# A change to a kernel

A Trainium2 kernel in Tile. Each change is traced through the code before it is run; then its result is given, and at the end why.

## The inputs

From the reference program:

~~~python
D_MODEL = 1024
BATCH = 1
SEQ = 256
DEPTH = 1
CHUNK = 64
Q_BLOCK = 128
MEM_LEN = 256
MEM_HEADS = 4
MEM_DIM = D_MODEL // MEM_HEADS
FOX_DIM = 64
FOX_W = D_MODEL // 4
FOX_HEADS = FOX_W // FOX_DIM
DIFF_QK_DIM = 32
DIFF_V_DIM = 2 * DIFF_QK_DIM
DIFF_W = D_MODEL // 4
DIFF_HEADS = DIFF_W // DIFF_V_DIM
HGRN_DIM = 128
HGRN_W = D_MODEL - FOX_W - DIFF_W
HGRN_HEADS = HGRN_W // HGRN_DIM
MIX_W = FOX_W + DIFF_W + HGRN_W
IN_SIZES = (FOX_W, FOX_W, FOX_W, FOX_HEADS, DIFF_W, DIFF_W, DIFF_W, HGRN_W, HGRN_W, HGRN_W, HGRN_W)
IN_W = sum(IN_SIZES)
N_EXPERTS = 16
N_GROUPS = 4
EXPERTS_PER_GROUP = N_EXPERTS // N_GROUPS
TOP_K = 2
EXPERT_FF = D_MODEL // 2
ALPHA = (2 * DEPTH) ** 0.25
BETA = (8 * DEPTH) ** -0.25
LN_EPS = 1e-5
kernel_name = 'hybrid_fox_diff_hgrn2_moe_encoder'
_drawn_inputs = setup_inputs
def setup_inputs(seed: int = 0) -> dict:
    key = jax.random.key(seed)
    ks = jax.random.split(key, 26)
    f32 = jnp.float32
    def nrm(k, shape, scale):
        return jax.random.normal(k, shape, f32) * scale
    d = D_MODEL
    return {
        'x': nrm(ks[0], (BATCH, SEQ, d), 1.0),
        'mem': nrm(ks[1], (BATCH, MEM_LEN, d), 1.0),
        'ln_in_g': 1.0 + nrm(ks[2], (d,), 0.02),
        'ln_in_b': nrm(ks[3], (d,), 0.02),
        'w_in': nrm(ks[4], (DEPTH, d, IN_W), d ** -0.5),
        'fox_fb': jax.random.uniform(ks[5], (DEPTH, FOX_HEADS), f32, 1.0, 3.0),
        'lam_q1': nrm(ks[6], (DEPTH, DIFF_QK_DIM), 0.1),
        'lam_k1': nrm(ks[7], (DEPTH, DIFF_QK_DIM), 0.1),
        'lam_q2': nrm(ks[8], (DEPTH, DIFF_QK_DIM), 0.1),
        'lam_k2': nrm(ks[9], (DEPTH, DIFF_QK_DIM), 0.1),
        'diff_norm_g': 1.0 + nrm(ks[10], (DEPTH, DIFF_V_DIM), 0.02),
        'hgrn_lb': nrm(ks[11], (DEPTH, HGRN_W), 0.1),
        'hgrn_norm_g': 1.0 + nrm(ks[12], (DEPTH, HGRN_DIM), 0.02),
        'w_out': nrm(ks[13], (DEPTH, MIX_W, d), BETA * MIX_W ** -0.5),
        'mem_wq': nrm(ks[14], (DEPTH, d, d), d ** -0.5),
        'mem_wk': nrm(ks[15], (DEPTH, d, d), d ** -0.5),
        'mem_wv': nrm(ks[16], (DEPTH, d, d), d ** -0.5),
        'mem_wo': nrm(ks[17], (DEPTH, d, d), BETA * d ** -0.5),
        'router_w': nrm(ks[18], (d, N_EXPERTS), d ** -0.5),
        'router_b': nrm(ks[19], (N_EXPERTS,), 0.01),
        'w1': nrm(ks[20], (DEPTH, N_EXPERTS, d, EXPERT_FF), d ** -0.5),
        'w3': nrm(ks[21], (DEPTH, N_EXPERTS, d, EXPERT_FF), d ** -0.5),
        'w2': nrm(ks[22], (DEPTH, N_EXPERTS, EXPERT_FF, d), BETA * EXPERT_FF ** -0.5),
        'ln_g': 1.0 + nrm(ks[23], (DEPTH, 3, d), 0.02),
        'ln_b': nrm(ks[24], (DEPTH, 3, d), 0.02),
    }
def setup_inputs(seed=0):
    import zlib
    import numpy as np
    out = dict(_drawn_inputs(seed))
    spreads = {}
    factors = {'lam_q1': 2.692,
     'lam_k1': 2.687,
     'lam_k2': 8.0,
     'diff_norm_g': 3.487,
     'hgrn_norm_g': 3.507}
    for name, (base, spread) in spreads.items():
        noise = np.random.default_rng([zlib.crc32(name.encode()), seed]).standard_normal(out[name].shape)
        drawn = base * np.exp(spread * noise) if base else spread * noise
        out[name] = jnp.asarray(drawn.astype(out[name].dtype))
    for name, factor in factors.items():
        out[name] = (out[name] * factor).astype(out[name].dtype)
    return out
~~~

## The kernel

This version passes the check below. Parts that the changes do not touch are left out, as marked.

~~~python
import math
from contextlib import ExitStack
import concourse.bass as bass
import concourse.tile as tile
from concourse import mybir
from concourse.masks import make_identity
from concourse._compat import with_exitstack
F32 = mybir.dt.float32
F32R = mybir.dt.float32r
BF = mybir.dt.bfloat16
I32 = mybir.dt.int32
AF = mybir.ActivationFunctionType
OP = mybir.AluOpType
AX = mybir.AxisListType
PSUM = bass.MemoryType.PSUM
P = 128
T = 256
D = 1024
KT = 8
NE = 16
FF = 512
CAP = 64
ALPHA = 2.0 ** 0.25
IALPHA = 1.0 / ALPHA
EPS = 1e-5
LAM_INIT = 0.2
NEG = -1e30
SLOT = 8 * 260
@with_exitstack
def encoder_kernel(
# ... lines 31 to 33 left out
    diff_norm_g, hgrn_norm_g, w_out, mem_wq, mem_wk, mem_wv, mem_wo,
    router_w, router_b, w1, w3, w2, ln_g, ln_b,
    out,
    dbg=None,
):
    nc = tc.nc
    V, S, G, TE = nc.vector, nc.scalar, nc.gpsimd, nc.tensor
    def tap(name, ap):
        if dbg is not None and name in dbg:
            nc.sync.dma_start(dbg[name], ap)
    x, mem, w_in, w_out = x[0], mem[0], w_in[0], w_out[0]
    mem_wq, mem_wk, mem_wv, mem_wo = mem_wq[0], mem_wk[0], mem_wv[0], mem_wo[0]
# ... lines 46 to 49 left out
    const = ctx.enter_context(tc.tile_pool(name="const", bufs=1))
    small = ctx.enter_context(tc.tile_pool(name="small", bufs=6))
    keep = ctx.enter_context(tc.tile_pool(name="keep", bufs=1))
    ringa = ctx.enter_context(tc.tile_pool(name="ringa", bufs=1))
    ps_ctx = ExitStack()
    pp_ = ps_ctx.enter_context(tc.tile_pool(name="pp", bufs=1, space=PSUM))
    pools = [None]
    ws = ctx.enter_context(tc.tile_pool(name="ws", bufs=1))
    xa = ctx.enter_context(tc.tile_pool(name="xa", bufs=1))
    mix_ctx = ExitStack()
    mix = mix_ctx.enter_context(tc.tile_pool(name="mix", bufs=1, side="right"))
    NA, NB_, NC_ = 3, 7, 6
    cnt = [0]
    class Ring:
        def __init__(self, slots):
            self.slots, self.pos = slots, 0
        def next(self, n=SLOT):
            pool, tag, bufs = self.slots[self.pos % len(self.slots)]
            self.pos += 1
            cnt[0] += 1
            return pool.tile([P, n], F32, tag=tag, name=f"w_{cnt[0]}", bufs=bufs)
    class Slots:
        def __init__(self, pool, tag, n, shape, dt=F32):
            self.pool, self.shape, self.dt = pool, shape, dt
            self.free = [f"{tag}{i}" for i in range(n)]
            self.held = {}
        def get(self, name):
            if not self.free:
                return None
            tag = self.free.pop(0)
            cnt[0] += 1
            t = self.pool.tile(self.shape, self.dt, tag=tag, name=f"{name}_{cnt[0]}", bufs=1)
            self.held[id(t)] = (tag, t)
            return t
        def need(self, name):
            while True:
                t = self.get(name)
                if t is not None:
                    return t
                yield "wait"
        def put(self, t):
            self.free.append(self.held.pop(id(t))[0])
    b1 = Slots(pp_, "b1", 2, [P, 512])
    b2 = Slots(pp_, "b2", 2, [P, 1024])
# ... lines 94 to 96 left out
    def t8(tag, dt=F32):
        cnt[0] += 1
        return xa.tile([P, KT, T], dt, tag=f"t8{tag}", name=f"t8{tag}_{cnt[0]}", bufs=1)
    def sm(shape, name, dt=F32):
        cnt[0] += 1
        return small.tile(shape, dt, tag=f"sm_{'_'.join(map(str, shape))}_{dt}", name=f"{name}_{cnt[0]}")
    def ps1(name):
        cnt[0] += 1
        return pools[0].tile([P, 512], F32, tag="p1", name=f"{name}_{cnt[0]}")
    xz = keep.tile([P, 2, D], F32, tag="xz", name="xz")
    mt = t8("A").rearrange("p k t -> p (k t)").rearrange("p (b c) -> p b c", b=2)
    for tb in range(2):
        nc.sync.dma_start(mt[:, tb, :], mem[tb * P:(tb + 1) * P, :])
    rows0 = []
    for i, a in enumerate((ln_in_g, ln_in_b)):
        rows0.append(x4.get(f"row{i}"))
        S.dma_start(rows0[i][0:1, :], a.unsqueeze(0))
    def load_w(src, c0, n, parts=1):
        t = ring.next()
        tv = t[:, :KT * n].rearrange("p (k n) -> p k n", k=KT)
        sv = src[:, c0:c0 + n].rearrange("(k p) n -> p k n", p=P)
        for i in range(parts):
            k = slice(i * KT // parts, (i + 1) * KT // parts)
            nc.sync.dma_start(tv[:, k, :], sv[:, k, :])
        return t, n
    S.preload_act_table_set("natural_log_exp_and_others")
    ident = const.tile([P, P], F32, tag="ident", name="ident")
    make_identity(nc, ident)
    gb0 = ws.tile([P, 2, D], F32, tag="act", name="gb0", bufs=1)
    for i in range(2):
        G.partition_broadcast(gb0[:, i, :], rows0[i][0:1, :])
        x4.put(rows0[i])
    identb = const.tile([P, P], BF, tag="identb", name="identb")
    make_identity(nc, identb)
    epsc = const.tile([P, 2], F32, tag="epsc", name="epsc")
    G.memset(epsc[:, 0:1], EPS)
    G.memset(epsc[:, 1:2], EPS * IALPHA * IALPHA)
    rowU = mix.tile([P, 2, P], F32, tag="rowU", name="rowU")
    G.memset(rowU, 1.0)
    G.affine_select(out=rowU[:, 0, :], in_=rowU[:, 0, :], compare_op=OP.is_ge, fill=0.0,
                    base=0, pattern=[[1, P]], channel_multiplier=-1)
    rowG = mix.tile([P, 2, P], F32, tag="rowG", name="rowG")
    G.memset(rowG, 8.0)
    G.affine_select(out=rowG[:, 1, :], in_=rowG[:, 1, :], compare_op=OP.is_gt, fill=0.0,
                    base=0, pattern=[[-1, P]], channel_multiplier=1)
    foxm = mix.tile([P, 2, 2, P], BF, tag="foxm", name="foxm")
    G.memset(foxm, 0.0)
    for i in range(2):
        G.affine_select(out=foxm[:, i, 1, :], in_=foxm[:, i, 1, :], compare_op=OP.is_ge,
                        fill=NEG, base=0, pattern=[[-1, P]], channel_multiplier=1)
    dfm = mix.tile([P, 3, P], BF, tag="dfm", name="dfm")
# ... lines 148 to 150 left out
    LEVELS = [128, 64, 32, 16, 8, 4, 2]
    lmask = {}
    for B in LEVELS[2:]:
        h = B // 2
        m = mix.tile([P, P // B, h], BF, tag=f"lm{B}", name=f"lm{B}")
        G.memset(m, 1.0)
        G.affine_select(out=m, in_=m, compare_op=OP.is_ge, fill=0.0, base=0,
                        pattern=[[-B, P // B], [0, h]], channel_multiplier=1)
        G.affine_select(out=m, in_=m, compare_op=OP.is_ge, fill=0.0, base=h - 1,
                        pattern=[[B, P // B], [0, h]], channel_multiplier=-1)
        lmask[B] = m.rearrange("p a b -> p (a b)")
    ones_seg = mix.tile([P, 8, 64], BF, tag="ones_seg", name="ones_seg")
    G.memset(ones_seg, 1.0)
    G.memset(ones_seg[:, :, 0:1], 0.0)
    strict = const.tile([P, 2, P], BF, tag="strict", name="strict")
    G.memset(strict, 1.0)
    G.affine_select(out=strict[:, 0, :], in_=strict[:, 0, :], compare_op=OP.is_gt, fill=0.0,
                    base=0, pattern=[[1, P]], channel_multiplier=-1)
    iota1 = const.tile([P, CAP], F32, tag="iota1", name="iota1")
    G.iota(iota1, pattern=[[1, CAP]], base=1, channel_multiplier=0,
           allow_small_or_imprecise_dtypes=True)
    grp16 = const.tile([P, NE], F32, tag="grp16", name="grp16")
    G.iota(grp16, pattern=[[1, 4], [0, 4]], base=0, channel_multiplier=0,
           allow_small_or_imprecise_dtypes=True)
    iota16 = const.tile([P, NE], F32, tag="iota16", name="iota16")
    G.iota(iota16, pattern=[[1, NE]], base=0, channel_multiplier=0,
           allow_small_or_imprecise_dtypes=True)
    def load_gb(ln, t):
        gb = t.rearrange("p (a d) -> p a d", a=2)
        for i, a in enumerate((ln_g, ln_b)):
            nc.sync.dma_start(gb[:, i, :], a[0, ln:ln + 1, :].to_broadcast([P, D]))
        return gb
    def rsqrt(dst, v, eps_ap, eps, n, beside=None):
        l = sm([P, n], "rs_l")
        S.activation(l, v, AF.Ln, bias=eps_ap)
        S.activation(dst, l, AF.Exp, scale=-0.5)
        if beside:
            beside()
        a = sm([P, n], "rs_a")
        V.scalar_tensor_tensor(a, v, eps, dst, op0=OP.add, op1=OP.mult)
        V.tensor_mul(a, a, dst)
        V.tensor_scalar(a, a, -0.5, 1.5, op0=OP.mult, op1=OP.add)
        V.tensor_mul(dst, dst, a)
    def ln_rows(dst, z, st, gb, eps_i, eps, then=None):
# ... lines 195 to 197 left out
        def first(half):
            c = slice(512 * half, 512 * half + 512)
            zc = z[half] if isinstance(z, list) else z[:, c]
            V.scalar_tensor_tensor(dst[:, c], zc, mv[:, 0:1], gb[:, 0, c], op0=OP.subtract, op1=OP.mult)
        rsqrt(r, mv[:, 1:2], epsc[:, eps_i:eps_i + 1], eps, 1, lambda: first(0))
        for half in range(2):
            c = slice(512 * half, 512 * half + 512)
            if half:
                first(1)
            V.scalar_tensor_tensor(dst[:, c], dst[:, c], r, gb[:, 1, c], op0=OP.mult, op1=OP.add)
            if then is not None:
                then(c)
            yield
    def do_split(full, a):
        hi, lo = a
        S.copy(hi, full)
        V.tensor_sub(lo, full, hi.bitcast(F32))
    def to_T(src, tb, a=None, full=None):
        c0, c1 = tb * P, (tb + 1) * P
        pss = []
        for half in range(2):
            ps = ps1("tr") if pools[0] else (yield from b1.need("tr"))
            for k in range(4):
                kt = 4 * half + k
                TE.transpose(ps[:, k * P:(k + 1) * P], src[:, kt * P:(kt + 1) * P], ident)
            pss.append(ps)
        yield
        for half, ps in enumerate(pss):
            k0, k1 = half * 4, half * 4 + 4
            i = ps.rearrange("p (k t) -> p k t", k=4)
            if full is None:
                do_split(i, [q[:, k0:k1, c0:c1] for q in a])
            elif half == 0:
                S.copy(full[:, k0:k1, c0:c1], i)
            else:
                V.tensor_copy(full[:, k0:k1, c0:c1], i)
            if not pools[0]:
                b1.put(ps)
    def split_w(j, half):
        t, n = j.w
        if half == 0:
            cnt[0] += 1
            j.ws = tuple(ws.tile([P, SLOT], F32R, tag=tag, name=f"{tag}_{cnt[0]}", bufs=2) for tag in ("wh", "wl"))
        sl = slice(half * 4 * n, (half + 1) * 4 * n)
        S.copy(j.ws[0][:, sl], t[:, sl])
        eng = G if f"{j.key}.{half}" in POOL_HALVES else V
        eng.tensor_sub(j.ws[1][:, sl], t[:, sl], j.ws[0][:, sl].bitcast(F32))
    def parts(j):
        return tuple(a[:, :KT * j.n].rearrange("p (k n) -> p k n", k=KT) for a in j.ws)
    def proj_a(o, w, cb, a):
        wh, wl = w
        ah, al = a
        c = slice(cb * P, (cb + 1) * P)
        for kt in range(KT):
            TE.matmul(o, wh[:, kt, c], ah[:, kt, :], start=(kt == 0), stop=False)
            TE.matmul(o, wh[:, kt, c], al[:, kt, :], start=False, stop=False)
        for kt in range(KT):
            TE.matmul(o, wl[:, kt, c], ah[:, kt, :], start=False, stop=(kt == KT - 1))
    def proj_b(o, w, tb, a, part=range(KT), first=True, last=True):
        wh, wl = w
        ah, al = a
        c = slice(tb * P, (tb + 1) * P)
        for n, kt in enumerate(part):
            TE.matmul(o, ah[:, kt, c], wh[:, kt, :], start=(first and n == 0), stop=False)
            TE.matmul(o, al[:, kt, c], wh[:, kt, :], start=False, stop=False)
        for n, kt in enumerate(part):
            TE.matmul(o, ah[:, kt, c], wl[:, kt, :], start=False, stop=(last and n == len(part) - 1))
    LOGEXP, SILU = "natural_log_exp_and_others", "silu_and_others"
    def preload(name):
        x = S.preload_act_table_set(name)
        if pools[0]:
            tc.keep_in_program_order(x)
    class Halves:
        def __init__(self, lo, hi):
            self.t = lo, hi
        def __getitem__(self, i):
            p, k, c = i
            if isinstance(k, int):
                return self.t[k // 4][p, k % 4, c]
            return self.t[k.start // 4][p, slice(k.start % 4, k.stop - k.start // 4 * 4), c]
    def act(dt=F32R):
        cnt[0] += 1
        return ws.tile([P, KT, T], dt, tag="act", name=f"act_{cnt[0]}", bufs=1)
    def act4(dt=F32R):
        cnt[0] += 1
        return ws.tile([P, 4, T], dt, tag="act4", name=f"act4_{cnt[0]}", bufs=2)
    def act_pair():
        return act(), Halves(act4(), act4())
    class Job:
        def __init__(self, name, src, c0, n, half, after=None):
            self.name, self.src, self.c0, self.n, self.half, self.after = name, src, c0, n, half, after
    WAIT = "wait"
    jobs, done, active = [], set(), []
    n_load, n_split, n_run = [0], [0], [0]
    AHEAD = NA
    def loads_ahead(n):
        while n_load[0] < min(n, len(jobs)):
            j = jobs[n_load[0]]
            j.w = load_w(j.src, j.c0, j.n, parts=2 if n_load[0] == 0 else 1)
            n_load[0] += 1
    def splits_ahead(n):
        while n_split[0] < min(n, 2 * len(jobs)):
            split_w(jobs[n_split[0] // 2], n_split[0] % 2)
            n_split[0] += 1
    def start(*gens):
        active.extend(gens)
    def tick():
        todo = list(active)
        while todo:
            blocked, moved = [], False
            for g in todo:
                n = len(active)
                try:
                    if next(g) == WAIT:
                        blocked.append(g)
                    else:
                        moved = True
                except StopIteration:
                    active.remove(g)
                    moved = True
                    n -= 1
                blocked += active[n:]
            todo = blocked if moved else []
    def run_half(half, beside=tick, first=False):
        i = n_run[0]
        j = jobs[i]
# ... lines 324 to 330 left out
        if half:
            j.after(j)
            done.add(j.name)
            n_run[0] += 1
    def run(n=1, extra=None, first=False):
        for _ in range(n):
            for half in range(2):
                run_half(half, first=first)
            if extra:
                extra()
    def drain():
        while active:
            tick()
    def begin(g):
        next(g)
        start(g)
    def finish(g):
        for _ in g:
            pass
    def until(*names):
        while not all(n in done for n in names):
            yield WAIT
    def rows2(t):
        return t.rearrange("p k t -> p (k t)").rearrange("p (b c) -> p b c", b=2)
    def job_a(name, src, c0, a, evac):
        def half(j, cb):
            if cb == 0:
                j.ps = bj.get(name)
            proj_a(j.ps[:, cb * T:(cb + 1) * T], parts(j), cb, a)
        def after(j):
            evac(j.ps.rearrange("p (a t) -> p a t", a=2))
            bj.put(j.ps)
        jobs.append(Job(name, src, c0, 256, half, after))
    def job_b(name, src, c0, a, evac):
        def half(j, tb):
            if tb == 0:
                j.ps = bj.get(name)
            proj_b(j.ps[:, tb * 256:(tb + 1) * 256], parts(j), tb, a)
        def after(j):
            evac(j.ps.rearrange("p (a t) -> p a t", a=2))
            bj.put(j.ps)
        jobs.append(Job(name, src, c0, 256, half, after))
    def to(op, dst):
        return lambda ps: op(dst, ps)
    def silu(dst, src):
        S.activation(dst, src, AF.Silu)
# ... lines 377 to 379 left out
    hc = mix.tile([P, 4, T], F32, tag="hc", name="hc")
    fq = mix.tile([P, 2, T], F32, tag="fq", name="fq")
    fk = mix.tile([P, 2, T], F32, tag="fk", name="fk")
    fv = mix.tile([P, 2, 256], F32, tag="fv", name="fv")
    dq = mix.tile([P, 2, T], F32, tag="dq", name="dq")
    dk = mix.tile([P, 2, T], F32, tag="dk", name="dk")
    dv = mix.tile([P, 2, 256], F32, tag="dv", name="dv")
    lf = const.tile([P, 2, 4], F32, tag="lf", name="lf")
    h = keep.tile([P, 2, D], F32, tag="h", name="h")
    blk1 = mix.tile([P, P], F32, tag="blk1", name="blk1")
# ... lines 390 to 392 left out
    hold = {}
    def hq(): return hold["hq"]
    def hk(): return hold["hk"]
    def hv(): return rows2(hold["hvg"][:, 0:4, :])
    def hgs(): return rows2(hold["hvg"][:, 4:8, :])
    def bc(ap, n):
        return ap.to_broadcast(list(ap.shape[:-1]) + [n])
    def hf_chain(i, ps):
        t = yield from x4.need("hfe")
# ... lines 402 to 405 left out
        S.activation(e, psv, AF.Abs)
        S.activation(e, e, AF.Exp, scale=-1.0)
        S.activation(e, e, AF.Ln, bias=1.0)
        yield
        V.scalar_tensor_tensor(l, psv, 0.0, e, op0=OP.min, op1=OP.subtract)
        V.scalar_tensor_tensor(k, psv, -1.0, l, op0=OP.mult, op1=OP.add)
        b1.put(ps)
        S.activation(k, k, AF.Exp)
        V.tensor_tensor_scan(hc[:, 2 * i:2 * i + 2, :].rearrange("p a t -> p (a t)"),
                             ones_seg.rearrange("p a b -> p (a b)"),
                             l.rearrange("p a t -> p (a t)"), 0.0, op0=OP.mult, op1=OP.add)
        x4.put(t)
        done.add(f"hc{i}")
    def job_hf(i):
        def half(j, cb):
            if cb == 0:
                j.ps = b1.get("hf")
            proj_a(j.ps[:, cb * T:(cb + 1) * T], parts(j), cb, hT)
        def after(j):
            if i == 0:
                preload(LOGEXP)
            start(hf_chain(i, j.ps))
        jobs.append(Job(f"hf{i}", w_in, 2052 + 256 * i, 256, half, after))
    def job_fv():
        def half(j, tb):
            ps = bj.get("fv")
            proj_b(ps[:, :260], parts(j), tb, hT)
            j.pss = ([] if tb == 0 else j.pss) + [ps]
        def after(j):
            for tb, ps in enumerate(j.pss):
                V.tensor_add(lf[:, tb, :], ps[:, 256:260], fb)
                V.tensor_copy(fv[:, tb, :], ps[:, :256])
                bj.put(ps)
            fe = sm([P, 2, 4], "fe")
            S.activation(fe, lf, AF.Abs)
            S.activation(fe, fe, AF.Exp, scale=-1.0)
            S.activation(fe, fe, AF.Ln, bias=1.0)
            V.scalar_tensor_tensor(lf, lf, 0.0, fe, op0=OP.min, op1=OP.subtract)
        jobs.append(Job("fv", w_in, 512, 260, half, after))
    def job_hi(i):
        job_b(f"hi{i}", w_in, 2564 + 256 * i, hT,
              lambda ps: V.tensor_copy(hv()[:, :, 256 * i:256 * i + 256], ps))
    def job_hg(i):
        def half(j, tb):
            if tb == 0:
                j.ps = bj.get("hg")
            proj_b(j.ps[:, tb * 256:(tb + 1) * 256], parts(j), tb, hT)
        jobs.append(Job(f"hg{i}", w_in, 3076 + 256 * i, 256, half, lambda j: begin(hg_chain(i, j.ps))))
    def hg_chain(i, ps):
        e = hgs()[:, :, 256 * i:256 * i + 256]
        psv = ps.rearrange("p (a t) -> p a t", a=2)
        S.activation(e, psv, AF.Abs)
        S.activation(e, e, AF.Exp, scale=-1.0)
        S.activation(e, e, AF.Ln, bias=1.0)
        yield
        V.scalar_tensor_tensor(e, psv, 0.0, e, op0=OP.min, op1=OP.subtract)
        S.activation(e, e, AF.Exp)
        yield
        V.tensor_mul(e, e, psv)
        bj.put(ps)
    def job_hq(i):
        job_a(f"hq{i}", w_in, 1540 + 256 * i, hT, lambda ps: silu(hq()[:, 2 * i:2 * i + 2, :], ps))
    def job_mv(i):
        def evac(ps):
            if "mv" not in hold:
                hold["mv"] = rows2(t8("A"))
            V.tensor_copy(hold["mv"][:, :, 256 * i:256 * i + 256], ps)
        job_b(f"mv{i}", mem_wv, 256 * i, memT, evac)
    def job_mk(i):
        job_a(f"mk{i}", mem_wk, 256 * i, memT, to(S.copy, kT[:, 2 * i:2 * i + 2, :]))
    def job_mq(i):
        def evac(ps):
            if "qT" not in hold:
                hold["qT"] = t8("B")
            S.copy(hold["qT"][:, 2 * i:2 * i + 2, :], ps)
        job_a(f"mq{i}", mem_wq, 256 * i, h1T, evac)
    sts = {}
    def res_mm(ln, j, i, tb, a):
        proj_b(j.ps[:, :256], parts(j), tb, a)
    def res_out(ln, j, i, tb, ps=None):
        c = slice(256 * i, 256 * i + 256)
        if (ln, tb) not in sts:
            sts[ln, tb] = const.tile([P, 4, 6], F32, tag=f"st{ln}{tb}", name=f"st{ln}{tb}")
        V.scalar_tensor_tensor(xz[:, tb, c], j.ps[:, :256] if ps is None else ps, IALPHA, h[:, tb, c],
                               op0=OP.mult, op1=OP.add)
        V.bn_stats(sts[ln, tb][:, i, :], xz[:, tb, c])
    def job_res(ln, wsrc, i, a):
        def half(j, tb):
            if tb == 1:
                res_out(ln, j, i, 0)
                bj.put(j.ps)
            j.ps = bj.get(f"z{i}")
            res_mm(ln, j, i, tb, a)
        def after(j):
            res_out(ln, j, i, 1)
            bj.put(j.ps)
        jobs.append(Job(f"z{ln}{i}", wsrc, 256 * i, 256, half, after))
    yTs, h1T, at = [], [], []
    ORDER = ("mk0 mk1 mk2 hq0 hq1 hf0 hf1 dq dk dv fv fq fk hg0 hi0 hg1 hi1 mk3 mv0 "
# ... lines 505 to 507 left out
    for name in ORDER:
        if name == "fv":
            job_fv()
        elif name in ("dq", "dk", "fq", "fk"):
            c0 = {"dq": 772, "dk": 1028, "fq": 0, "fk": 256}[name]
            job_a(name, w_in, c0, hT, to(S.copy, {"dq": dq, "dk": dk, "fq": fq, "fk": fk}[name]))
        elif name == "dv":
            job_b(name, w_in, 1284, hT, to(V.tensor_copy, dv))
        else:
            makers[name[:2]](int(name[2]))
        jobs[-1].key = name
    POOL_HALVES = "mo2.1 mo3.1".split()
    loads_ahead(1)
    nc.sync.dma_start(xz[:, 0, :], x[0:P, :])
    loads_ahead(2)
    nc.sync.dma_start(xz[:, 1, :], x[P:2 * P, :])
    rw = const.tile([P, KT, NE], F32, tag="rw", name="rw")
    rb = const.tile([P, NE], F32, tag="rb", name="rb")
    fb = const.tile([P, 4], F32, tag="fb", name="fb")
    vc = const.tile([P, 2], F32, tag="vc", name="vc")
    lamv = const.tile([P, 4, 32], F32, tag="lamv", name="lamv")
    def small_loads():
        nc.sync.dma_start(fb, fox_fb.to_broadcast([P, 4]))
        for i, a in enumerate((lam_q1, lam_k1, lam_q2, lam_k2)):
            nc.sync.dma_start(lamv[:, i, :], a.to_broadcast([P, 32]))
        nc.sync.dma_start(vc[:, 0:1], hgrn_norm_g.rearrange("o p -> p o"))
        for i in range(2):
            nc.sync.dma_start(vc[64 * i:64 * i + 64, 1:2], diff_norm_g.rearrange("o p -> p o"))
        nc.sync.dma_start(rw, router_w.rearrange("(k p) e -> p k e", p=P))
        nc.sync.dma_start(rb, router_b.unsqueeze(0).to_broadcast([P, NE]))
    for tb in range(2):
        finish(to_T(mt[:, tb, :], tb, memT))
    def ln_in_chain(tb):
        st = sm([P, 2, 6], "st")
        for c in range(2):
            V.bn_stats(st[:, c, :], xz[:, tb, c * 512:(c + 1) * 512])
        yield
        yield from ln_rows(h[:, tb, :], xz[:, tb, :], st, gb0, 0, EPS)
        yield from to_T(h[:, tb, :], tb, hT)
# ... lines 547 to 555 left out
    A = hA[:, :1024].rearrange("p (n t) -> p n t", n=8)
    A01 = hA[:, 1024:1536].rearrange("p (n t) -> p n t", n=4)
    G.memset(hA[:, :1024], 0.0)
    def apply_level(sp, B):
        hB = B // 2
        o = hA[:, :1024].rearrange("p (n b x) -> p n b x", n=8, x=B)[:, :, :, hB:]
        i = sp.rearrange("p (n b x) -> p n b x", n=8, x=hB)
        if B >= 64:
            for b in range(P // B):
                r = slice(b * B, b * B + hB)
                V.tensor_copy(o[r, :, b, :], i[r, :, b, :])
        else:
            m = lmask[B].bitcast(mybir.dt.int16).unsqueeze(1).to_broadcast([P, 8, 64])
            V.copy_predicated(o, m.rearrange("p n (b x) -> p n b x", x=hB), i)
    def level_chain(B):
        X = yield from x4.need(f"X{B}")
# ... lines 572 to 618 left out
    def diag_chain():
        sp = yield from b2.need("Sd")
        kf, qf = (a.rearrange("p a t -> p (a t)") for a in (hk(), hq()))
        for n in range(8):
            c = slice(n * P, (n + 1) * P)
            TE.matmul(sp[:, c], kf[:, c], qf[:, c], start=True, stop=True)
        yield
        V.copy_predicated(A, identb.bitcast(mybir.dt.int16).unsqueeze(1).to_broadcast([P, 8, P]),
                          sp.rearrange("p (n t) -> p n t", n=8))
        b2.put(sp)
        levels_left.discard(0)
# ... lines 630 to 641 left out
        for tb in range(2):
# ... lines 643 to 653 left out
        S.activation(sq, po, AF.Square, scale=math.sqrt(1.0 / 128))
# ... lines 655 to 670 left out
        for tb in range(2):
# ... lines 672 to 677 left out
    def y_ready():
        yield from until("hq0", "hq1", "hg0", "hg1", "hf0", "hf1", "hi0", "hi1", "dq", "dk", "dv", "fq", "fk", "fv")
        if not yTs:
            yTs.extend((t8("B", F32R), t8("C", F32R)))
    def softmax_rows(ps_view, dst_view, nh, scale, name):
        mx = sm([P, nh], name + "mx")
        V.reduce_max(mx, ps_view, axis=AX.X)
        nm = sm([P, nh], name + "nm")
        V.tensor_scalar_mul(nm, mx, -scale)
        se = sm([P, nh], name + "se")
        for i in range(nh):
            S.activation(dst_view[:, i], ps_view[:, i], AF.Exp, scale=scale,
                         bias=nm[:, i:i + 1], accum_out=se[:, i:i + 1])
        return se
    def fox_chain():
        yield from until("fv", "fq", "fk")
        L = mix.tile([P, 4, 3, P], F32, tag="w6", name="L", bufs=1)
# ... lines 695 to 699 left out
        fP = mix.tile([P, 1536], F32, tag="fP", name="fP", bufs=1)
        pvs = []
        for tb in range(2):
# ... lines 703 to 748 left out
        PT = mix.tile([P, 1536], F32, tag="w6", name="PT", bufs=1)
        PT0 = PT[:, :1024].rearrange("p (h t) -> p h t", h=4)
        PT1 = PT[:, 1024:1536].rearrange("p (h t) -> p h t", h=4)
        for tb, sb in ((0, 0), (1, 0), (1, 1)):
# ... lines 753 to 764 left out
        for pr in range(2):
# ... lines 766 to 775 left out
    DSC = 32 ** -0.5
    dst = {}
    def diff_prep():
        dg8 = const.tile([P, 1], F32, tag="dg8", name="dg8")
        V.tensor_scalar_mul(dg8, vc[:, 1:2], 1.0 - LAM_INIT)
        V.tensor_mul(lamv[:, 0, :], lamv[:, 0, :], lamv[:, 1, :])
        V.tensor_mul(lamv[:, 1, :], lamv[:, 2, :], lamv[:, 3, :])
        ls = sm([P, 2], "ls")
        V.reduce_sum(ls, lamv[:, 0:2, :], axis=AX.X)
        S.activation(ls, ls, AF.Exp)
        lam = const.tile([P, 1], F32, tag="lam", name="lam")
        V.scalar_tensor_tensor(lam, ls[:, 0:1], LAM_INIT, ls[:, 1:2], op0=OP.add, op1=OP.subtract)
        dst["lam"], dst["g"] = lam, dg8
# ... lines 789 to 810 left out
        for tb in range(2):
# ... lines 812 to 814 left out
        for tb in range(2):
# ... lines 816 to 822 left out
        for tb in range(2):
            V.tensor_scalar(e[:, 1, cs[tb]], e[:, 1, cs[tb]], se[:, 1, tb:tb + 1], None, op0=OP.mult)
        for tb in range(2):
# ... lines 826 to 839 left out
        rows = slice(64 * hj, 64 * hj + 64)
# ... lines 841 to 864 left out
        S.activation(rs, rs, AF.Exp, scale=-0.5)
# ... lines 866 to 875 left out
    def diffs():
        yield from until("dq", "dk")
        diff_prep()
        for hd in range(4):
            start(diff_chain(hd))
            yield
            yield
# ... lines 883 to 887 left out
    rb_pool = ctx.enter_context(tc.tile_pool(name="ringb", bufs=1, side="right"))
    ering = Ring([(rb_pool, f"wb{i}", 1) for i in range(NB_ - 1)])
    gb1 = load_gb(0, rb_pool.tile([P, 2048], F32, tag=f"wb{NB_ - 1}", name="gb1", bufs=1))
    def load_chunk(e, i, r=None):
        tv = (r or ering).next(2048).rearrange("p (k n) -> p k n", k=4)
        if i < 4:
            src = (w1, w3)[i // 2][e, 512 * (i % 2):512 * (i % 2) + 512, :]
        else:
            src = w2[e, :, 512 * (i - 4):512 * (i - 4) + 512]
        nc.sync.dma_start(tv, src.rearrange("(k p) n -> p k n", p=P))
        return tv
    echunks = []
    for pr in range(NE // 2):
# ... lines 901 to 904 left out
    def expert_chunks(n):
        for _ in range(min(n, len(echunks) - n_chunk[0])):
            e, i = echunks[n_chunk[0]]
            experts[e // 2][e % 2][i] = load_chunk(e, i)
            n_chunk[0] += 1
    def expert_ahead(pr):
        expert_chunks(12 * (pr + 1) - n_chunk[0])
    EPSA = EPS * IALPHA * IALPHA
    LEAD = 8
    WARM = (4, 2, 2, 2, 6)
    def run_to(name, extra=None):
        while n_run[0] < len(ORDER) and ORDER[n_run[0]] != name:
            run(extra=extra)
    one_chunk = lambda: expert_chunks(1) if n_chunk[0] < NB_ - 1 else None
    def ln1_chain(tb):
        yield from ln_rows(h[:, tb, :], xz[:, tb, :], sts[0, tb], gb1, 1, EPSA)
        yield from to_T(h[:, tb, :], tb, h1T)
# ... lines 922 to 931 left out
        for tb in range(2):
# ... lines 933 to 967 left out
    def go(*heads):
        for hd in heads:
            next(mem[hd], None)
# ... lines 971 to 989 left out
    def part(n, hd):
        for tb in range(2):
            proj_b(js[n].ps[:, tb * 256:(tb + 1) * 256], parts(js[n]), tb, at, range(2 * hd, 2 * hd + 2),
                   hd == 0 and tb == 0, hd == 3 and tb == 1)
    go(0, 3, 1, 3)
    part(0, 0)
# ... lines 996 to 1005 left out
    finish(mem[3])
    ering.slots += [(xa, f"t8{t}", 1) for t in "FB"]
    expert_chunks(NB_ + 4 - n_chunk[0])
    splits_ahead(2 * i + 6)
    for tb in range(2):
# ... lines 1011 to 1014 left out
    for tb in range(2):
# ... lines 1016 to 1024 left out
    scores = const.tile([P, 2, NE], F32, tag="scores", name="scores")
    selb = const.tile([P, 2, NE], BF, tag="selb", name="selb")
    gate = const.tile([P, 2, NE], F32, tag="gate", name="gate")
    pos = const.tile([P, 2, NE], F32, tag="pos", name="pos")
    pgT = const.tile([P, 2, P], F32R, tag="pgT", name="pgT")
    poh = const.tile([P, 2, 2 * P], F32R, tag="poh", name="poh")
    gs8 = const.tile([P, 2, 8], F32, tag="gs8", name="gs8")
    V.memset(gs8, NEG)
    pp = pp_.tile([P, 1024], F32, tag="b20", name="pos", bufs=1)
    lgs = [pp_.tile([P, 1024], F32, tag="b21", name="lg", bufs=1)]
    def logits(tb, kts):
        lg = lgs[tb][:, :NE]
        for kt in kts:
            TE.matmul(lg, h2T[:, kt, tb * P:(tb + 1) * P], rw[:, kt, :], start=(kt == 0), stop=(kt == KT - 1))
    def route(tb):
        z = sm([P, NE], "z")
        S.activation(z, lgs[tb][:, :NE], AF.Exp, scale=-1.0)
        yield
        V.tensor_scalar_add(z, z, 1.0)
# ... lines 1044 to 1058 left out
        def top(src, n):
            m8 = sm([P, 8], "m8")
            i8 = sm([P, 8], "i8", mybir.dt.uint32)
            f8 = sm([P, 8], "f8")
            V.max(m8, src)
            yield
            V.max_index(i8, m8, src)
            yield
            V.tensor_copy(f8[:, 0:n], i8[:, 0:n])
            yield
            return f8
        f8 = yield from top(gs8[:, tb, :], 1)
        pen = sm([P, NE], "pen")
        V.tensor_scalar(pen, grp16, f8[:, 0:1], NEG, op0=OP.not_equal, op1=OP.mult)
        yield
        V.tensor_add(pen, pen, bf)
# ... lines 1075 to 1079 left out
        V.scalar_tensor_tensor(se, iota16, f8[:, 1:2], se, op0=OP.is_equal, op1=OP.add)
        o = pp[:, tb * NE:(tb + 1) * NE]
        if tb == 0:
            TE.matmul(o, strict[:, 0, :], selb[:, 0, :], start=True, stop=True)
        else:
            TE.matmul(o, strict[:, 1, :], selb[:, 0, :], start=True, stop=False)
            TE.matmul(o, strict[:, 0, :], selb[:, 1, :], start=False, stop=True)
        yield
        V.scalar_tensor_tensor(pos[:, tb, :], o, 1.0, selb[:, tb, :], op0=OP.add, op1=OP.mult)
        yield
    def gates(tb):
        oh = sm([P, NE], "oh")
        V.tensor_mul(oh, selb[:, tb, :], scores[:, tb, :])
        gsum = sm([P, 1], "gsum")
        V.reduce_sum(gsum, oh, axis=AX.X)
        V.reciprocal(gsum, gsum)
        V.tensor_scalar(gate[:, tb, :], oh, gsum, IALPHA, op0=OP.mult, op1=OP.mult)
    h2p = [None, None]
    def gather_mm(q, tb, xgs):
        V.tensor_tensor(poh[:, tb].rearrange("p (e c) -> p e c", e=4),
                        iota1.unsqueeze(1).to_broadcast([P, 4, CAP]),
                        bc(pos[:, tb, 4 * q:4 * q + 4].unsqueeze(2), CAP), op=OP.is_equal)
        for kt in range(KT):
            for i in range(2):
                TE.matmul(xgs[kt // 2][:, kt % 2 * 256:(kt % 2 + 1) * 256], h2p[i][:, tb, kt * P:(kt + 1) * P],
                          poh[:, tb], start=(tb == 0 and kt % 2 == 0 and i == 0),
                          stop=(tb == 1 and kt % 2 == 1 and i == 1))
    def tr_half(tb, half):
        ps = b1.get("tr")
        for k in range(4):
            kt = 4 * half + k
            TE.transpose(ps[:, k * P:(k + 1) * P], h[:, tb, kt * P:(kt + 1) * P], ident)
        S.copy(h2T[:, 4 * half:4 * half + 4, tb * P:(tb + 1) * P], ps.rearrange("p (k t) -> p k t", k=4))
        b1.put(ps)
    def warm(n):
        for _ in range(n):
            TE.matmul(wm[:, :P], ident, ident, start=True, stop=True)
    def z_mm(n, tb):
        j = js[n]
        j.ps = (bj if tb else b1).get("z")
        res_mm(1, j, 2 + n, tb, at)
    def z_out(n, tb):
        res_out(1, js[n], 2 + n, tb)
        (bj if tb else b1).put(js[n].ps)
    z_mm(0, 0)
    z_out(0, 0)
# ... lines 1126 to 1132 left out
    z_mm(1, 1)
    ering.slots += ring.slots + [(ws, "wl", 2)] * 2
    expert_chunks(NA + 2)
    ering.slots += [(xa, "t8A", 1), (xa, "t8C", 1)]
    tr_half(0, 0)
    tr_half(0, 1)
    logits(0, range(KT))
    z_out(1, 1)
    wm = bj.get("wm")
    lgs.append(bj.get("lg"))
    warm(WARM[0])
    r0, r1 = route(0), route(1)
# ... lines 1145 to 1147 left out
    h2p[0] = ws.tile([P, 2, D], F32R, tag="act", name="h2hi", bufs=1)
# ... lines 1149 to 1158 left out
    h2p[1] = keep.tile([P, 2, D], F32R, tag="xz", name="h2lo")
    G.tensor_sub(h2p[1][:, 0, :], h[:, 0, :], h2p[0][:, 0, :].bitcast(F32))
    for _ in range(LEAD):
# ... lines 1162 to 1165 left out
    for _ in r0:
# ... lines 1167 to 1173 left out
    for tb in range(2):
# ... lines 1175 to 1178 left out
    xg4 = ws.tile([P, KT, 2 * P], F32, tag="wh", name="xg4", bufs=2)
    def gather_out(xgs):
        for i in range(4):
            (S.copy, V.tensor_copy)[i % 2](xg4[:, 2 * i:2 * i + 2, :], xgs[i].rearrange("p (k t) -> p k t", k=2))
    gather_out(xgs0)
    pc = pp[:, 2 * NE:3 * NE]
    TE.matmul(pc, strict[:, 1, :], selb[:, 0, :], start=True, stop=False)
    TE.matmul(pc, strict[:, 1, :], selb[:, 1, :], start=False, stop=True)
    cmax = sm([P, 1], "cmax")
    V.reduce_max(cmax, pc, axis=AX.X)
    cmaxi = const.tile([P, 1], I32, tag="cmaxi", name="cmaxi")
    V.tensor_copy(cmaxi, cmax)
    preload(SILU)
    expert_chunks(2)
    man_ctx.close()
    ps_ctx.close()
    pools[0] = ctx.enter_context(tc.tile_pool(name="p8", bufs=8, space=PSUM, reuse_waits="tile"))
    yhl = ws.tile([P, 2, 512], F32R, tag="act4", name="yhl", bufs=2)
    pk = ws.tile([P, 4, 256], F32, tag="act4", name="pk", bufs=2)
    ering.slots.append((ws, "wh", 2))
    gsl = const.tile([P, NE // 2], F32, tag="gsl", name="gsl")
    def gather(q):
        xgs = [ps1("xg") for _ in range(4)]
        for tb in range(2):
            gather_mm(q, tb, xgs)
        gather_out(xgs)
    def by_slots(pr):
        gt = ps1("gt")
        p = poh[:, :, pr % 2 * P:(pr % 2 + 1) * P].bitcast(F32)
        for tb in range(2):
            TE.transpose(gt[:, tb * P:(tb + 1) * P], p[:, tb], ident)
        for tb in range(2):
            TE.matmul(gt[:, 2 * P:2 * P + 2], p[:, tb], gate[:, tb, 2 * pr:2 * pr + 2], start=(tb == 0), stop=(tb == 1))
        V.tensor_copy(pgT, gt[:, :2 * P].rearrange("p (b t) -> p b t", b=2))
        for ee in range(2):
            r = slice(64 * ee, 64 * ee + 64)
            V.tensor_copy(gsl[r, pr:pr + 1], gt[r, 2 * P + ee:2 * P + ee + 1])
    def stage1(pr, ee, we):
        hp = []
        for wi in range(2):
            hps = ps1(f"h{wi}")
            for kt in range(KT):
                for half in range(2):
                    TE.matmul(hps[64 * half:64 * half + 64, :256], xg4[:, kt, (2 * (pr % 2) + ee) * CAP:(2 * (pr % 2) + ee + 1) * CAP],
                              we[2 * wi + kt // 4][:, kt % 4, half * 256:half * 256 + 256],
                              start=(kt == 0), stop=(kt == KT - 1))
            hp.append(hps)
        hid = pk[:, ee]
        S.activation(hid, hp[0][:, :256], AF.Silu)
        V.tensor_mul(hid, hid, hp[1][:, :256])
    def hid_T(ee):
        hid = pk[:, ee]
        hps = ps1("hidT")
        for c in range(2):
            TE.transpose(hps[:, c * P:(c + 1) * P], hid[:, c * P:(c + 1) * P], ident)
        hidT = pk[:, 2 + ee].rearrange("p (c f s) -> p c f s", c=2, f=2)
        S.copy(hidT, hps[:, :2 * P].rearrange("p (c f s) -> p c f s", c=2, f=2))
        return hidT
    def stage2(pr, hidTs, wss, cps):
        for half in range(2):
            c = slice(half * 512, half * 512 + 512)
            yp = ps1("y")
            for kt in range(4):
                for ee in range(2):
                    TE.matmul(yp[64 * ee:64 * ee + 64, :], hidTs[ee][:, kt % 2, kt // 2, :],
                              wss[ee][4 + half][:, kt, :], start=(kt == 0), stop=(kt == 3))
            S.activation(yhl[:, 0], yp, AF.Copy, scale=gsl[:, pr:pr + 1])
            V.scalar_tensor_tensor(yhl[:, 1], yp, gsl[:, pr:pr + 1], yhl[:, 0].bitcast(F32),
                                   op0=OP.mult, op1=OP.subtract)
            for tb in range(2):
                cp = ps1("cp") if cps is None else cps[tb][half]
                for i in range(2):
                    TE.matmul(cp, pgT[:, tb, :], yhl[:, i], start=(cps is None and i == 0), stop=(i == 1))
                if cps is None:
                    V.tensor_add(h[:, tb, c], cp, h[:, tb, c])
    def overflow(slots):
        hx, hid2 = (slots[i][0].tile([P, 2048], F32, tag=slots[i][1], name=f"ov{i}", bufs=slots[i][2])
                    for i in range(2))
        hx = hx.rearrange("p (k t) -> p k t", k=KT)
        hid2 = hid2.rearrange("p (a b c) -> p a b c", a=2, b=2)
        wr = Ring(slots[2:])
        for tb in range(2):
            finish(to_T(h2p[0][:, tb, :].bitcast(F32), tb, full=hx))
            for half in range(2):
                ps = ps1("otr")
                for k in range(4):
                    kt = 4 * half + k
                    TE.transpose(ps[:, k * P:(k + 1) * P], h2p[1][:, tb, kt * P:(kt + 1) * P].bitcast(F32), ident)
                o = hx[:, 4 * half:4 * half + 4, tb * P:(tb + 1) * P]
                V.tensor_add(o, o, ps.rearrange("p (k t) -> p k t", k=4))
        go = scores
        V.tensor_scalar(go, pos, float(CAP), None, op0=OP.is_gt)
        V.tensor_mul(go, go, gate)
        for e in range(NE):
            for wi in range(2):
                we = [load_chunk(e, 2 * wi + i, wr) for i in range(2)]
                for tb in range(2):
                    hps = ps1(f"oh{wi}")
                    for kt in range(KT):
                        TE.matmul(hps, hx[:, kt, tb * P:(tb + 1) * P], we[kt // 4][:, kt % 4, :],
                                  start=(kt == 0), stop=(kt == KT - 1))
                    if wi == 0:
                        S.activation(hid2[:, 0, tb], hps, AF.Silu)
                    else:
                        V.tensor_mul(hid2[:, 0, tb], hid2[:, 0, tb], hps)
            for tb in range(2):
                tp = ps1("ohT")
                for c in range(4):
                    TE.transpose(tp[:, c * P:(c + 1) * P], hid2[:, 0, tb, c * P:(c + 1) * P], ident)
                V.tensor_copy(hid2[:, 1, tb], tp)
            we = [load_chunk(e, 4 + i, wr) for i in range(2)]
            for tb in range(2):
                for half in range(2):
                    c = slice(half * 512, half * 512 + 512)
                    yp = ps1("oy")
                    for kt in range(4):
                        TE.matmul(yp, hid2[:, 1, tb, kt * P:(kt + 1) * P], we[half][:, kt, :],
                                  start=(kt == 0), stop=(kt == 3))
                    V.scalar_tensor_tensor(h[:, tb, c], yp, go[:, tb, e:e + 1], h[:, tb, c],
                                           op0=OP.mult, op1=OP.add)
    LAST = NE // 2 - 1
    rv = nc.values_load(cmaxi[0:1, 0:1], min_val=0, max_val=T)
    for pr in range(NE // 2):
        expert_ahead(pr + 1)
        if pr == LAST:
            n = len(ering.slots)
            rest = [ering.slots[(ering.pos + i) % n] for i in range(n - 12)]
            gb3, rows = (rest[i][0].tile([P, 2048], F32, tag=rest[i][1], name=f"gb3{i}", bufs=rest[i][2])
                         for i in range(2))
            gb3 = gb3.rearrange("p (a d) -> p a d", a=2)
            for i, a in enumerate((ln_g, ln_b)):
                nc.sync.dma_start(rows[0:1, i * D:(i + 1) * D], a[0, 2:3, :])
                G.partition_broadcast(gb3[:, i, :], rows[0:1, i * D:(i + 1) * D])
            with tc.If(rv > CAP):
                overflow(rest[1:])
        wss = experts[pr]
        stage1(pr, 0, wss[0])
        by_slots(pr)
        stage1(pr, 1, wss[1])
        hidTs = [hid_T(0)]
        if pr % 2 and pr < LAST:
            gather(pr // 2 + 1)
        hidTs.append(hid_T(1))
        cps = None
        if pr == LAST:
            preload(LOGEXP)
            cps = [[ps1("cp"), ps1("cp")] for _ in range(2)]
            for tb in range(2):
                for half in range(2):
                    TE.matmul(cps[tb][half], ident, h[:, tb, half * 512:half * 512 + 512],
                              start=True, stop=False)
        stage2(pr, hidTs, wss, cps)
    for tb in range(2):
        st = sm([P, 2, 6], "st")
        for half in range(2):
            V.bn_stats(st[:, half, :], cps[tb][half])
        finish(ln_rows(h[:, tb, :], cps[tb], st, gb3, 1, EPSA,
                       lambda c: nc.sync.dma_start(out[tb * P:(tb + 1) * P, c], h[:, tb, c])))
_INS = ['x', 'mem', 'ln_in_g', 'ln_in_b', 'w_in', 'fox_fb', 'lam_q1', 'lam_k1', 'lam_q2', 'lam_k2',
        'diff_norm_g', 'hgrn_norm_g', 'w_out', 'mem_wq', 'mem_wk', 'mem_wv', 'mem_wo',
        'router_w', 'router_b', 'w1', 'w3', 'w2', 'ln_g', 'ln_b']
_OUTS = [((1, 256, 1024), 'float32')]
def kernel(**inputs):
    import numpy as _np
    import concourse.bacc as _bacc
    import concourse.tile as _tile
    from concourse import mybir as _mybir
    from concourse.bass_utils import run_bass_kernel_spmd as _run
    nc = _bacc.Bacc("TRN2", target_bir_lowering=False, num_devices=1)
    arrays, args = {}, []
    for name in _INS:
        a = _np.ascontiguousarray(inputs[name])
        arrays[f"in_{name}_dram"] = a
        args.append(nc.dram_tensor(f"in_{name}_dram", a.shape, _mybir.dt.from_np(a.dtype), kind="ExternalInput").ap())
    for i, (shape, dtype) in enumerate(_OUTS):
        dt = _mybir.dt.from_np(_np.dtype(dtype))
        args.append(nc.dram_tensor(f"out_{i}_dram", shape, dt, kind="ExternalOutput").ap())
    with _tile.TileContext(nc) as tc:
        encoder_kernel(tc, *args)
    r = _run(nc, [arrays], core_ids=[0])
    got = tuple(r.results[0][f"out_{i}_dram"] for i in range(len(_OUTS)))
    return got[0]
~~~

## The check

Each version is built for the chip and then run in the instruction-level simulator with its race detector on. The run must end, and the outputs must be finite and agree with the reference within bounds. A version can fail by a data race, a semaphore race, a deadlock, NaN or inf, wrong values, a read of memory that it has not written, or a refusal by the build. The simulator fills memory that was never written with NaN and refuses most reads of bytes that still belong to an earlier tile. Tile gives a tile its slot at its first write; tiles of one tag take their slots in the order in which the code first writes them, while other ready work may be reordered; a deadlock over slots is found when the kernel is built.

## Change 1, to the kernel above

~~~diff
--- before.py
+++ after.py
@@ -264,9 +264,7 @@
             TE.matmul(o, ah[:, kt, c], wl[:, kt, :], start=False, stop=(last and n == len(part) - 1))
     LOGEXP, SILU = "natural_log_exp_and_others", "silu_and_others"
     def preload(name):
-        x = S.preload_act_table_set(name)
-        if pools[0]:
-            tc.keep_in_program_order(x)
+        S.preload_act_table_set(name)
     class Halves:
         def __init__(self, lo, hi):
             self.t = lo, hi
@@ -1234,23 +1232,24 @@
         hidT = pk[:, 2 + ee].rearrange("p (c f s) -> p c f s", c=2, f=2)
         S.copy(hidT, hps[:, :2 * P].rearrange("p (c f s) -> p c f s", c=2, f=2))
         return hidT
-    def stage2(pr, hidTs, wss, cps):
-        for half in range(2):
-            c = slice(half * 512, half * 512 + 512)
-            yp = ps1("y")
-            for kt in range(4):
-                for ee in range(2):
-                    TE.matmul(yp[64 * ee:64 * ee + 64, :], hidTs[ee][:, kt % 2, kt // 2, :],
-                              wss[ee][4 + half][:, kt, :], start=(kt == 0), stop=(kt == 3))
-            S.activation(yhl[:, 0], yp, AF.Copy, scale=gsl[:, pr:pr + 1])
-            V.scalar_tensor_tensor(yhl[:, 1], yp, gsl[:, pr:pr + 1], yhl[:, 0].bitcast(F32),
-                                   op0=OP.mult, op1=OP.subtract)
-            for tb in range(2):
-                cp = ps1("cp") if cps is None else cps[tb][half]
-                for i in range(2):
-                    TE.matmul(cp, pgT[:, tb, :], yhl[:, i], start=(cps is None and i == 0), stop=(i == 1))
-                if cps is None:
-                    V.tensor_add(h[:, tb, c], cp, h[:, tb, c])
+    def stage2(pr, half, hidTs, wss):
+        yp = ps1("y")
+        for kt in range(4):
+            for ee in range(2):
+                TE.matmul(yp[64 * ee:64 * ee + 64, :], hidTs[ee][:, kt % 2, kt // 2, :],
+                          wss[ee][4 + half][:, kt, :], start=(kt == 0), stop=(kt == 3))
+        return yp
+    def split_y(pr, yp):
+        S.activation(yhl[:, 0], yp, AF.Copy, scale=gsl[:, pr:pr + 1])
+        V.scalar_tensor_tensor(yhl[:, 1], yp, gsl[:, pr:pr + 1], yhl[:, 0].bitcast(F32),
+                               op0=OP.mult, op1=OP.subtract)
+    def combine(half, tb, cp=None):
+        c = slice(half * 512, half * 512 + 512)
+        o = ps1("cp") if cp is None else cp
+        for i in range(2):
+            TE.matmul(o, pgT[:, tb, :], yhl[:, i], start=(cp is None and i == 0), stop=(i == 1))
+        if cp is None:
+            V.tensor_add(h[:, tb, c], o, h[:, tb, c])
     def overflow(slots):
         hx, hid2 = (slots[i][0].tile([P, 2048], F32, tag=slots[i][1], name=f"ov{i}", bufs=slots[i][2])
                     for i in range(2))
@@ -1297,37 +1296,50 @@
                     V.scalar_tensor_tensor(h[:, tb, c], yp, go[:, tb, e:e + 1], h[:, tb, c],
                                            op0=OP.mult, op1=OP.add)
     LAST = NE // 2 - 1
-    rv = nc.values_load(cmaxi[0:1, 0:1], min_val=0, max_val=T)
-    for pr in range(NE // 2):
-        expert_ahead(pr + 1)
-        if pr == LAST:
-            n = len(ering.slots)
-            rest = [ering.slots[(ering.pos + i) % n] for i in range(n - 12)]
-            gb3, rows = (rest[i][0].tile([P, 2048], F32, tag=rest[i][1], name=f"gb3{i}", bufs=rest[i][2])
-                         for i in range(2))
-            gb3 = gb3.rearrange("p (a d) -> p a d", a=2)
-            for i, a in enumerate((ln_g, ln_b)):
-                nc.sync.dma_start(rows[0:1, i * D:(i + 1) * D], a[0, 2:3, :])
-                G.partition_broadcast(gb3[:, i, :], rows[0:1, i * D:(i + 1) * D])
-            with tc.If(rv > CAP):
-                overflow(rest[1:])
+    cps = []
+    def pair(pr):
         wss = experts[pr]
         stage1(pr, 0, wss[0])
-        by_slots(pr)
         stage1(pr, 1, wss[1])
         hidTs = [hid_T(0)]
-        if pr % 2 and pr < LAST:
+        if pr:
+            for tb in range(2):
+                combine(1, tb)
+        hidTs.append(hid_T(1))
+        by_slots(pr)
+        if pr == LAST:
+            for tb in range(2):
+                cps.append([ps1("cp"), ps1("cp")])
+                for half in range(2):
+                    TE.matmul(cps[tb][half], ident, h[:, tb, half * 512:half * 512 + 512], start=True, stop=False)
+        elif pr % 2:
             gather(pr // 2 + 1)
-        hidTs.append(hid_T(1))
-        cps = None
-        if pr == LAST:
-            preload(LOGEXP)
-            cps = [[ps1("cp"), ps1("cp")] for _ in range(2)]
-            for tb in range(2):
-                for half in range(2):
-                    TE.matmul(cps[tb][half], ident, h[:, tb, half * 512:half * 512 + 512],
-                              start=True, stop=False)
-        stage2(pr, hidTs, wss, cps)
+        yp = stage2(pr, 0, hidTs, wss)
+        split_y(pr, yp)
+        yp = stage2(pr, 1, hidTs, wss)
+        for tb in range(2):
+            combine(0, tb, cps[tb][0] if cps else None)
+        split_y(pr, yp)
+    rv = nc.values_load(cmaxi[0:1, 0:1], min_val=0, max_val=T)
+    with tc.manual_schedule():
+        for pr in range(LAST):
+            expert_ahead(pr + 1)
+            pair(pr)
+        n = len(ering.slots)
+        rest = [ering.slots[(ering.pos + i) % n] for i in range(n - 12)]
+        gb3, rows = (rest[i][0].tile([P, 2048], F32, tag=rest[i][1], name=f"gb3{i}", bufs=rest[i][2])
+                     for i in range(2))
+        gb3 = gb3.rearrange("p (a d) -> p a d", a=2)
+        for i, a in enumerate((ln_g, ln_b)):
+            nc.sync.dma_start(rows[0:1, i * D:(i + 1) * D], a[0, 2:3, :])
+            G.partition_broadcast(gb3[:, i, :], rows[0:1, i * D:(i + 1) * D])
+    with tc.If(rv > CAP):
+        overflow(rest[1:])
+    with tc.manual_schedule():
+        preload(LOGEXP)
+        pair(LAST)
+        for tb in range(2):
+            combine(1, tb, cps[tb][1])
     for tb in range(2):
         st = sm([P, 2, 6], "st")
         for half in range(2):
~~~

### Trace

1. The diff, hunk by hunk.
   - `preload`: the `tc.keep_in_program_order(x)` call goes; the ScalarE table load stays.
   - `stage2` is cut into `stage2(pr, half, ...)` (PSUM tag `p1`), `split_y` (writes `yhl`, reads `gsl`) and `combine` (reads `pgT` and `yhl`, writes a `p1` tile or `cps`, adds into `h`).
   - The main loop becomes `pair(pr)`. `combine(1, tb)` of a pair moves into the next pair, `by_slots(pr)` moves after `hid_T(1)`, and `gather` moves after `by_slots`.
   - Pairs 0 to 6 run under `tc.manual_schedule()`, then the `gb3` and `rows` loads, the `If` outside it, then `preload(LOGEXP)`, `pair(7)` and the last two combines in a second region.

2. Is `yhl` overwritten before its deferred reader? In a pair the writes and reads are: `combine(1, tb)` reads the old half 1; `split_y` writes half 0; `combine(0, tb)` for tb 0 and 1 reads it; the second `split_y` writes half 1. For pr = 0, `if pr:` skips the first read, so nothing unwritten is read. For pr = 3 the half 1 read comes from pair 2. After pair 7 the final `combine(1, tb, cps[tb][1])` reads pair 7's half 1. `yhl` is one tile allocated once, so each write waits on the tracked reads before it.

3. Does deferred half 1 see the right `pgT`? `pgT` is overwritten only in `by_slots(pr)`. In pair 3, `combine(1, tb)` precedes `by_slots(3)`, so it reads the slots of pair 2. `combine(0, tb)` of pair 3 follows `by_slots(3)`. Scaling uses `gsl[:, pr:pr + 1]`, written by `by_slots(pr)` on both 64-row halves before either `split_y(pr, ...)`. This closes.

4. Does `gather` replace `poh` or `xg4` too early? `gather(pr // 2 + 1)` runs at pr = 1, 3, 5, giving q = 1, 2, 3. `by_slots(pr)` reads columns `pr % 2 * P` just before it. Both `stage1` calls have read `xg4` by then. Pair 2 reads columns 0:128 and pair 3 reads 128:256 of q = 1. At pr = 7 the first branch is taken and no gather is traced. Indices agree with the data.

5. The residual seed at pair 7: `cps[tb][half]` gets `ident` times `h` with `start=True`. For half 1, `h` must already hold pair 6's second half. `combine(1, tb)` with `cp=None` adds it earlier in the same call, and the TensorE read depends on that VectorE write. `combine(0, tb, cps[tb][0])` uses `start=False`, and the last `combine` for half 1 as well. Each pair of combines ends with `stop=(i == 1)`. `cps` is an empty list for pairs 0 to 6, so `if cps` gives None there. Four lists entries are four tiles in all, `cps[0][0]` to `cps[1][1]`.

6. PSUM count in `p8`: eight slots of one 2 KiB bank. Pair 7 writes h0, h1, h0, h1, hidT, cp, cp, hidT, gt, then four cps, then y and y. The first nine have their readers traced before the cps. Live at the peak: four cps and two y, six of eight. A gather holds four `xg`, while the other earlier tiles have readers already traced. In pairs 0 to 6 the peak at `combine(0, tb)` is the second y plus the cp tiles. Accumulation groups never share a bank across tiles, and the two 64-row halves of h and y lie in different quadrants. The Trainium skill, in the page on PSUM, says clearing is per bank and quadrant, so the two starts do not disturb each other.

7. `pk`: `hid_T(0)` of pair pr+1 writes `pk[:, 2]`. Its readers, both `stage2` halves of pair pr, are traced earlier. `hid_T(1)` precedes the `stage2` that reads `hidTs[1]`. No stale operand.

8. Weight slots under a manual schedule. `expert_ahead(1)` is traced before `pair(0)` and raises the count to 24 chunks. The printed `ering` additions are 6, 2, 3 + 2, 2 and 1; counts such as `expert_chunks(NB_ + 4 - n_chunk[0])`, giving 11, suggest about 19 slots with some in hidden lines. Chunk 19 would then take the slot of chunk 0, whose reader `stage1(0, 0, ...)` comes later in the code. Is that a cycle? The loads sit on the `nc.sync` queue alone. If each engine keeps its own order, TensorE needs only chunks 0 to 11 for pair 0, all traced ahead of the blocked load, so it proceeds and frees the slots. Middle trip, pr = 3: loads reach 60, and pair 3 uses chunks 36 to 47, again ahead of the blocked ones. At pr = 6 the total is 96. For these loads and their TensorE readers, a cycle needs one global order over all engines. The printed lines do not establish that, and it remains the principal doubt.

9. Removing `expert_ahead(8)`: `min(n, len(echunks) - n_chunk[0])` is already 0 after pr = 6. `ering.pos` is therefore the same, and `rest` names the n - 12 slots that do not hold pair 7. Their earlier chunks belong to pair 6 or before, and both `stage2` halves of pair 6 are traced before `gb3` is written. `overflow(rest[1:])` reuses the slot of `rows` after its broadcasts, which are traced first.

10. The `If` now lies between pair 6's second `split_y` and its combine. `overflow` touches `h`, `scores`, `pos`, `gate`, `ident`, `h2p`, its own slots and `p1` tiles. It does not write `yhl`, `pgT`, `gsl` or `poh`. Both it and the deferred combine only add into `h`, so either order gives the same sum up to rounding. The y tile of pair 6 was fully read by `split_y` before the block.

11. `preload(LOGEXP)` now precedes `stage1(7, ...)`, which uses `AF.Silu`. Does Silu run on the wrong tables? The Trainium skill's ScalarE page warns that a missing function gives wrong values without a fault, and states that a back-end pass puts a load before every activation that needs one. That load covers Silu, and others cover the Ln and Exp of the last `rsqrt`. The early preload costs time rather than values. Dropping `keep_in_program_order` loses only a placement: the SILU call was made with `pools[0]` still None, so it never took that branch.

12. Operands: `split_y` and `combine` use the same engines and spaces as before. `scalar_tensor_tensor` reads one PSUM tensor, `yp`, and `tensor_add` reads one PSUM tensor, `o`. No DMA or GpSimd instruction meets PSUM.

13. Weighing. The data flow of the deferral closes at every buffer. The riskiest new access is the `pgT` read in `combine(1, tb)`, closed by its place before `by_slots(pr)`. Left open are how a manual schedule treats loads traced ahead of the readers that free their slots, where a build deadlock would be the first failure, and, less, the table order before Silu. Neither is shown to fail, so the forecast is that the version passes.

Verdict before the run: it passes the check (chance of passing: 73 in 100).

### Result

The version passed the check.

## Why change 1 passed

A near version read memory that it had not written, or went out of bounds:

~~~text
RuntimeError: Attempt to read data for psum tensor cp_772_5877 (id: 378) accessed memory that's potentially conflicting with
  - h1_779_5934 (line 105, id: 385)
~~~

From that version to this one:

~~~diff
--- before.py
+++ after.py
@@ -1297,5 +1297,6 @@
                                            op0=OP.mult, op1=OP.add)
     LAST = NE // 2 - 1
-    def pair(pr, cps=None):
+    cps = []
+    def pair(pr):
         wss = experts[pr]
         stage1(pr, 0, wss[0])
@@ -1307,5 +1308,10 @@
         hidTs.append(hid_T(1))
         by_slots(pr)
-        if pr % 2 and pr < LAST:
+        if pr == LAST:
+            for tb in range(2):
+                cps.append([ps1("cp"), ps1("cp")])
+                for half in range(2):
+                    TE.matmul(cps[tb][half], ident, h[:, tb, half * 512:half * 512 + 512], start=True, stop=False)
+        elif pr % 2:
             gather(pr // 2 + 1)
         yp = stage2(pr, 0, hidTs, wss)
@@ -1313,5 +1319,5 @@
         yp = stage2(pr, 1, hidTs, wss)
         for tb in range(2):
-            combine(0, tb, cps and cps[tb][0])
+            combine(0, tb, cps[tb][0] if cps else None)
         split_y(pr, yp)
     rv = nc.values_load(cmaxi[0:1, 0:1], min_val=0, max_val=T)
@@ -1332,10 +1338,5 @@
     with tc.manual_schedule():
         preload(LOGEXP)
-        cps = [[ps1("cp"), ps1("cp")] for _ in range(2)]
-        pair(LAST, cps)
-        for tb in range(2):
-            for half in range(2):
-                TE.matmul(cps[tb][half], ident, h[:, tb, half * 512:half * 512 + 512],
-                          start=True, stop=False)
+        pair(LAST)
         for tb in range(2):
             combine(1, tb, cps[tb][1])
~~~

The easiest place to break is the residual seed of pair 7. `combine` given a `cp` uses `start=False`, so `cps[tb][half]` must already hold `ident` times `h`. That seed must also come after pair 6's deferred `combine(1, tb)`, which still adds into `h`. The seed loop after `by_slots(pr)` inside `pair` meets both orders.

The near version called `ps1("cp")` four times before `pair` and seeded after it. Tile gives a slot at the first write, so `cps[0][0]` got its slot from the accumulating matmul of `combine(0, 0, ...)`. By the `cnt` numbering, four cps from 772 are followed by h0, h1, h0 and h1_779, so cp_772 is likely `cps[0][0]`. In pair 7 the first writes run h0, h1, h0, h1, hidT, cp, cp, hidT, gt, y, y, then `cps[0][0]`. The twelfth falls eight after the fourth, which is h1_779, in a pool with `bufs=8`. The `start=False` matmul therefore reads bytes of h1_779, as the message says.

The deciding rule, an accumulation needs an earlier start in its tile (or, on trn2, a memset of it to 0 first), comes from the skill's PSUM page; the message shows the read of h1_779's bytes. On a chip (not run), the late `start=True` seed would also overwrite the half 0 sums, giving wrong values.

The trace in hindsight. The forecast was right. Step 5 decided it: it sets the `start=True` seed against the later `start=False` combines and places it after pair 6's add into `h`. Step 6 lists the right tile order.

Step 8 rests on a guess: "about 19 slots". Its own printed additions, 6, 2, 3 + 2, 2 and 1, make 16; `ring` and other additions are left out, so neither the total nor chunk 19 reusing chunk 0's slot is shown. Its load counts 24, 60 and 96 recount correctly. The pass settles its doubt about a build deadlock. Step 13 calls the `pgT` read riskiest, while the near version broke at the seed that step 5 covers. Step 11's table order is settled only for the simulator; the chip was not run.

To carry over. When accumulating matmuls are moved into a function that receives PSUM tiles, check that each tile's `start=True` seed is issued before its first `start=False` matmul, and after the last update of the data it copies.
